# A change to a kernel

A Trainium2 kernel in Tile. Each change is traced through the code before it is run; then its result is given, and at the end why.

## The inputs

From the reference program:

~~~python
D_MODEL = 1024
BATCH = 1
SEQ = 1024
DEPTH = 1
RET_HEADS = 4
RET_DK = 256
RET_DV = 512
RET_CHUNK = 128
RET_QK_W = RET_HEADS * RET_DK
RET_V_W = RET_HEADS * RET_DV
ATT_GROUPS = ((128, 1), (512, 4), (2048, 16))
N_ATT_GROUPS = len(ATT_GROUPS)
ATT_HEADS_PER_GROUP = 4
ATT_HEAD_DIM = 128
ATT_GROUP_W = ATT_HEADS_PER_GROUP * ATT_HEAD_DIM
N_ATT_HEADS = N_ATT_GROUPS * ATT_HEADS_PER_GROUP
REL_BUCKETS = 32
REL_MAX_DIST = 2048
D_FF = 4 * D_MODEL
N_BRANCHES = 2
RMS_EPS = 1e-6
GN_EPS = 1e-5
ROPE_BASE = 10000.0
IN_SIZES = ([RET_QK_W, RET_QK_W, RET_V_W, RET_V_W]
            + [ATT_GROUP_W] * (3 * N_ATT_GROUPS)
            + [D_MODEL] * N_BRANCHES)
IN_COLS = sum(IN_SIZES)
IN_OFFSETS = [sum(IN_SIZES[:i + 1]) for i in range(len(IN_SIZES) - 1)]
kernel_name = "hybrid_retention_dilated_attn_block"
_drawn_inputs = setup_inputs
def setup_inputs(seed: int = 0) -> dict:
    key = jax.random.key(seed)
    ks = jax.random.split(key, 18)
    nrm = jax.random.normal
    f32 = jnp.float32
    return {
        "x": nrm(ks[0], (BATCH, SEQ, D_MODEL), f32),
        "c": nrm(ks[1], (BATCH, D_MODEL), f32),
        "w_ada": nrm(ks[2], (DEPTH, D_MODEL, 6 * D_MODEL), f32) * D_MODEL ** -0.5,
        "b_ada": nrm(ks[3], (DEPTH, 6 * D_MODEL), f32) * 0.02,
        "norm1_g": 1.0 + 0.02 * nrm(ks[4], (DEPTH, D_MODEL), f32),
        "w_in": nrm(ks[5], (DEPTH, D_MODEL, IN_COLS), f32) * D_MODEL ** -0.5,
        "rel_bias": nrm(ks[6], (REL_BUCKETS, N_ATT_HEADS), f32) * 0.5,
        "ret_gn_g": 1.0 + 0.02 * nrm(ks[7], (DEPTH, RET_V_W), f32),
        "ret_gn_b": 0.02 * nrm(ks[8], (DEPTH, RET_V_W), f32),
        "w_ret_out": nrm(ks[9], (DEPTH, RET_V_W, D_MODEL), f32) * RET_V_W ** -0.5,
        "w_att_out": nrm(ks[10], (DEPTH, ATT_GROUP_W, D_MODEL), f32) * ATT_GROUP_W ** -0.5,
        "w_o": nrm(ks[11], (DEPTH, D_MODEL, D_MODEL), f32) * D_MODEL ** -0.5,
        "norm2_g": 1.0 + 0.02 * nrm(ks[12], (DEPTH, D_MODEL), f32),
        "w_ff1": nrm(ks[13], (DEPTH, D_MODEL, D_FF), f32) * D_MODEL ** -0.5,
        "w_ff2": nrm(ks[14], (DEPTH, D_FF, D_MODEL), f32) * D_FF ** -0.5,
        "norm_f_g": 1.0 + 0.02 * nrm(ks[15], (D_MODEL,), f32),
    }
def setup_inputs(seed=0):
    import zlib
    import numpy as np
    out = dict(_drawn_inputs(seed))
    spreads = {}
    factors = {'norm1_g': 5.291,
     'ret_gn_g': 21.418,
     'ret_gn_b': 21.525,
     'norm2_g': 13.749,
     'norm_f_g': 21.063,
     'rel_bias': 14.762}
    for name, (base, spread) in spreads.items():
        noise = np.random.default_rng([zlib.crc32(name.encode()), seed]).standard_normal(out[name].shape)
        drawn = base * np.exp(spread * noise) if base else spread * noise
        out[name] = __import__('jax').numpy.asarray(drawn.astype(out[name].dtype))
    for name, factor in factors.items():
        out[name] = (out[name] * factor).astype(out[name].dtype)
    return out
~~~

## The kernel

This version passes the check below. Parts that the changes do not touch are left out, as marked.

~~~python
import itertools
import math
from contextlib import ExitStack
import numpy as np
import concourse.bass as bass
import concourse.tile as tile
from concourse import mybir
from concourse._compat import with_exitstack
F32 = mybir.dt.float32
F32R = mybir.dt.float32r
AF = mybir.ActivationFunctionType
ALU = mybir.AluOpType
AX = mybir.AxisListType
P = 128
D = 1024
S = 1024
NK = D // P
H = 4
C = 128
# ... lines 20 to 25 left out
QSCALE = 128 ** -0.5
# ... lines 27 to 42 left out
class Steps:
    def __init__(self, nc, pool, depth):
        self.nc, self.pool, self.depth = nc, pool, depth
        self.steps = []
# ... lines 47 to 49 left out
    def add(self, body, loads=(), manual=False):
        self.steps.append((list(loads), body, manual))
    def run(self, pre):
        nc = self.nc
        flat = [ld for loads, _, _ in self.steps for ld in loads]
        raws = {}
        state = {"issued": 0, "used": 0, "hold": len(flat)}
        def issue(hold=None):
            state["hold"] = hold or state["hold"]
            while state["issued"] < min(state["hold"], state["used"] + self.depth):
                i = state["issued"]
                raw = self.pool.tile([P, 1024], F32, tag="raw", name=f"raw{i}")
                src = flat[i][0]
# ... lines 63 to 68 left out
        def prepare(s, room, only=False):
# ... lines 70 to 72 left out
            while len(results[s]) < len(loads):
                prep = loads[len(results[s])][1]
# ... lines 75 to 86 left out
        for s, (loads, body, manual) in enumerate(self.steps):
            prepare(s, len(loads))
            mine = weights_of(s)
            args = [r for r in results[s] if r is not None]
# ... lines 91 to 103 left out
def block_kernel(ctx, tc, io, stop=None, dbg=None):
    nc = tc.nc
    ctx.enter_context(tc.manual_schedule())
    def fv(t):
        return t.bitcast(F32)
    dram = ctx.enter_context(tc.tile_pool(name="dram", bufs=1, space=bass.MemoryType.DRAM))
    cst = ctx.enter_context(tc.tile_pool(name="cst", bufs=1))
    wraw = ctx.enter_context(tc.tile_pool(name="wraw", bufs=3))
    whl = ctx.enter_context(tc.tile_pool(name="whl", bufs=3))
    PS = {}
    def banks(single):
# ... lines 115 to 118 left out
        PS["p"] = PS["ctx"].enter_context(tc.tile_pool(name=f"psum{PS['i']}", bufs=2, space=bass.MemoryType.PSUM,
                                                       reuse_waits="tile"))
        PS["n"] = 8 if single else 4
    banks(True)
    def ps_mm(name):
        return PS["p"].tile([P, 2, 512], F32, tag="mm", bufs=2, name=name)
# ... lines 125 to 136 left out
    steps = Steps(nc, wraw, 3)
    def split_w(raw):
        hi = whl.tile([P, 1024], F32R, tag="wh", name=raw.name + "h")
        lo = whl.tile([P, 1024], F32R, tag="wl", name=raw.name + "l")
# ... lines 141 to 144 left out
    def mm3(outs, w, xs, first, last, skip=False):
# ... lines 146 to 157 left out
    class Blocks:
# ... lines 159 to 163 left out
        def prep(self, *items):
            for q, n in items:
                b11, b12 = self.raw[q, 1][:, :512], self.raw[q, 1][:, 512:]
                b21, b22 = self.raw[q, 2][:, :512], self.raw[q, 2][:, 512:]
                if self.low and self.low[:2] == (q, {"s2": "s1", "s4": "s2"}.get(n)):
                    self.flush()
                if n[0] == "s":
                    if n == "s1":
                        self.s[q] = self.sums(f"{self.name}s{q}")
                    src = self.s[q][:, int(n == "s3")]
                    x, y = {"s1": (b21, b22), "s2": (src, b11), "s3": (b21, b11), "s4": (src, b12)}[n]
                    nc.vector.tensor_add(src, x, y)
                else:
                    src = {"11": b11, "12": b12, "22": b22}[n]
                kind = self.slots.pop(0)
                t = self.place(kind, f"{self.name}w{q}{n}")
                nc.scalar.copy(t[:, :512], src)
                self.flush()
                self.low = q, n, t, src
                self.w[q, n] = t, kind
        def flush(self):
            if self.low:
                _, _, t, src = self.low
# ... lines 187 to 218 left out
        def run(self, items, sums, before=lambda q, n: None, after=lambda q, n: None):
# ... lines 220 to 324 left out
        ps = ps_s(f"pb{g}")[:12, :384]
# ... lines 326 to 328 left out
    def bias_out(g):
        nc.sync.dma_start(brow_d[g], bias_cut(rows, g)[:12])
        for a in range(4):
            src = brow_d[g][4 * g + a:4 * g + a + 1]
# ... lines 333 to 338 left out
    def mod_prep(i):
        def prep(raw):
            nc.vector.scalar_tensor_tensor(raw, raw, 1.0, cb, op0=ALU.mult, op1=ALU.mult,
                                           accum_out=mods[:, i:i + 1])
            nc.vector.tensor_add(mods[:, i:i + 1], mods[:, i:i + 1], vec[:, VC_BADA + i:VC_BADA + i + 1])
# ... lines 344 to 360 left out
    def proj_mm(ps, w, ks=range(NK)):
        outs = ps if isinstance(ps, list) else [ps[:, 0, :], ps[:, 1, :]]
        for k in ks:
            mm3(outs, wk(w, k), hx[k], k == 0, k == NK - 1)
    def proj_gen(ps, w):
        for k in range(NK):
            proj_mm(ps, w, [k])
            yield
    def at(gen, n, call):
        for i, _ in enumerate(gen):
            if i == n:
                call()
            yield
    def drain(gen):
        for _ in gen:
            pass
    def weave(main, n, fill, m, lag=0, rest=True):
        done = 0
        for i, _ in enumerate(main):
            while i >= lag and done * (n - lag) < (i + 1 - lag) * m:
                next(fill, None)
                done += 1
        if rest:
            drain(fill)
    ret_ctx = ExitStack()
    R = {}
    def open_ret():
        x_ctx.close()
        R["p"] = ret_ctx.enter_context(tc.tile_pool(name="ret", bufs=1, reuse_waits="tile"))
# ... lines 390 to 398 left out
    def new_head(h):
        hd["qk"] = R["p"].tile([P, 4, S], F32, tag="qk", name=f"qk{h}")
# ... lines 401 to 418 left out
    qk_d = [[dram.tile([P, S], F32, name=f"qkd{h}{i}") for i in range(4)] for h in range(H)]
    def flat(ps):
        return ps.rearrange("p a b -> p (a b)")
    def wv_prep(raw):
        hi, lo = etile(raw.name + "vh", F32R), etile(raw.name + "vl", F32R)
# ... lines 424 to 426 left out
    def jit_qk(h, c):
        p = R["p"]
        src = hd["qk"][:, :, c * C:(c + 1) * C]
# ... lines 430 to 433 left out
    def s_kt(h, c):
        p = R["p"]
        t = hd["j", c]
        ps = ps_s(f"sT{h}{c}")
# ... lines 438 to 445 left out
                nc.tensor.transpose(pk[:, i, :], hd["qk"][:, 2 + i, c * C:(c + 1) * C], ident)
# ... lines 447 to 455 left out
        if pk is not None:
            kd = ct[:, CS_KDEC + h:CS_KDEC + h + 1]
            kh = p.tile([P, 2, P], F32R, tag="kh", bufs=1, name=f"kh{h}{c}")
            kl = p.tile([P, 2, P], F32R, tag="kl", bufs=1, name=f"kl{h}{c}")
# ... lines 460 to 462 left out
    def v_mm(ps, wv, c, ks=range(NK)):
# ... lines 464 to 470 left out
    def v_first(h):
        def body(ahead, *ws):
            hd["wv"] = list(ws)
            mms = [ps_mm(f"v{h}{i}") for i in range(2)]
            pss = hd["vp"] = [mms[c // 2][:, c % 2, :] for c in range(4)]
            for c in range(4):
                v_mm(pss[c], ws, c, range(4))
                if c == 1 and h > 0:
                    on_T(h - 1, NC - 1)
                    u_final(h - 1, (0, 1))
                    ahead(0)
                    u_final(h - 1, (2, 3))
            ahead(0)
        return body
    def v_rest(h):
        def body(ahead, *ws):
            p = R["p"]
            ws = hd["wv"] + list(ws)
            vh, vl = [], []
            for c in range(0, NC, 2):
                for lst, n in ((vh, "vh"), (vl, "vl")):
                    t = vtile(f"{n}{h}{c}", F32R)
                    lst += [t[:, :DV], t[:, DV:]]
            hd["v"] = list(zip(vh, vl))
            rot = itertools.chain(rotate(h, 0), rotate(h, 1))
            for n, c in enumerate((0, 2, 1, 3, 4, 5, 6, 7)):
# ... lines 497 to 502 left out
                nc.scalar.copy(vh[c], ps)
                nc.vector.tensor_sub(vl[c], ps, fv(vh[c]))
# ... lines 505 to 513 left out
        return body
    def on_T(h, c):
# ... lines 516 to 519 left out
        for e in range(4):
            nc.scalar.copy(hd["on"][e][:, c * C:(c + 1) * C], po[:, e, :])
# ... lines 522 to 529 left out
    def chunk(h, c, ahead, w=None):
# ... lines 531 to 533 left out
        if c % 2 == 0:
            hd["rgw"] = w
            hd["rgp"] = ps_mm(f"rg{h}{c}")
        if c == 6 and h + 1 < H:
            new_head(h + 1)
        ks = range(4 * (c % 2), 4 * (c % 2) + 4)
        vh, vl = hd["v"][c]
        st, sh, sl = R["state"], R["sh"], R["sl"]
        kvs = []
        if c < NC - 1:
            kh, kl = hd["k", c]
            for i in range(2):
                kv = ps_s(f"kv{h}{c}{i}")
                mm3([kv], (kh[:, i, :], kl[:, i, :]), [(vh, vl)], True, True)
                kvs.append(kv)
        proj_mm(hd["rgp"], hd["rgw"], ks[:2])
        for i, kv in enumerate(kvs):
            if c == 0:
                nc.vector.tensor_copy(st[:, i, :], kv)
            else:
                nc.vector.scalar_tensor_tensor(st[:, i, :], st[:, i, :], float(GAMMA[h] ** C), kv,
                                               op0=ALU.mult, op1=ALU.add)
# ... lines 556 to 563 left out
        mm3([po], hd["s", c], [(vh, vl)], c == 0, True)
        if c < NC - 1:
            for i in range(2):
                nc.scalar.copy(sh[:, i, :], st[:, i, :])
                nc.vector.tensor_sub(sl[:, i, :], st[:, i, :], fv(sh[:, i, :]))
# ... lines 569 to 572 left out
        proj_mm(hd["rgp"], hd["rgw"], ks[2:])
# ... lines 574 to 578 left out
        nc.vector.tensor_scalar(gr, ba[:, 1:2], ct[:, CS_QD2 + h:CS_QD2 + h + 1], GN_EPS, op0=ALU.mult, op1=ALU.add)
# ... lines 580 to 582 left out
        nc.vector.tensor_scalar(on, po, ba[:, 0:1], gr, op0=ALU.subtract, op1=ALU.mult)
        hd["o", c] = on
        if c % 2 == 1:
            nc.scalar.activation(hd["srg"][c // 2], flat(hd["rgp"]), AF.Silu)
    def head_tail(h):
        on_T(h, NC - 1)
        u_final(h)
# ... lines 590 to 595 stand in the diff
        ws = slice((k % 2) * 512, (k % 2) * 512 + 512)
        if k == 0:
            av[g] = [ps_s(f"av{g}{c}") for c in range(NC)]
        if g == 0:
            parts = ((hh, 0), (hl, 0), (hh, 1)) if k == 0 else ((hh, 1), (hh, 0), (hl, 0))
# ... lines 601 to 609 left out
        for c in range(NC) if k == NK - 1 else ():
# ... lines 611 to 613 left out
            nc.scalar.copy(o, av[g][c])
            nc.sync.dma_start(va_d[g][c * C:(c + 1) * C], o)
    def split_first(raw):
        hi = whl.tile([P, 1024], F32R, tag="wh", name=raw.name + "h")
        lo = whl.tile([P, 1024], F32R, tag="wl", name=raw.name + "l")
        nc.scalar.copy(hi, raw)
        first["lows"].append(lambda: nc.vector.tensor_sub(lo, raw, fv(hi)))
        return hi, lo
    split_first.weight = True
    def av_first(kk):
        def body(ahead, w):
            for k in (2 * kk, 2 * kk + 1):
                if k == 0:
                    for j, rb in enumerate(first["rb"]):
                        nc.scalar.copy(rb1[:, 512 * j:512 * j + 512], rb)
# ... lines 629 to 642 left out
                if k == NK - 1:
                    ahead(1)
                    nc.sync.dma_start(cs, io["cossin"])
                    nc.sync.dma_start(decay, io["decay"])
        return body
# ... lines 648 to 653 left out
    def sums_of_h(name):
        low = None
        for m in range(4):
# ... lines 657 to 663 left out
            elif name == "t3":
                r = e1
                nc.vector.scalar_tensor_tensor(r, e1, dsh1[:, m:m + 1], o1, op0=ALU.add, op1=ALU.subtract)
            elif name == "t2":
                r = o1
                nc.vector.scalar_tensor_tensor(r, o1, sh, e0, op0=ALU.add, op1=ALU.add)
            else:
                r = o0
                nc.vector.scalar_tensor_tensor(r, o0, sh, o1, op0=ALU.add, op1=ALU.subtract)
# ... lines 673 to 675 left out
            if low:
                nc.vector.tensor_sub(low[0], low[1], fv(low[2]))
            hi, lo = XA[name, m]
            nc.scalar.copy(hi, r)
            low = lo, r, hi
        nc.vector.tensor_sub(low[0], low[1], fv(low[2]))
    def av_step(g, kk):
        def body(w):
            if (g, kk) == (1, 0):
                for m in range(4):
                    nc.sync.dma_start(h12_d[m][:, 0], fv(hh[2 * m][:, 512:]))
                    nc.sync.dma_start(h12_d[m][:, 1], fv(hl[2 * m][:, 512:]))
                sh = mods[:, SH1:SH1 + NK].rearrange("p (m j) -> p m j", j=2)
                nc.vector.tensor_sub(dsh1, sh[:, :, 0], sh[:, :, 1])
            for k in (2 * kk, 2 * kk + 1):
                av_k(g, k, w)
            if g == 1 and kk < 3:
                sums_of_h(("t1", "t3", "t2")[kk])
            if (g, kk) == (1, 3):
                a_load(0, 1)
                a_load(0, 2)
            if (g, kk) == (2, 1):
                BA.prep((0, "11"), (0, "s1"))
            if (g, kk) == (2, 2):
                a_load(1, 1)
# ... lines 701 to 713 stand in the diff
            r = wraw.tile([P, 1024], F32, tag="raw", name=f"wa{q}{part}")
        nc.sync.dma_start(r, src[2 * i + part - 1])
        BA.raw[q, part] = r
    def a_place(kind, name):
        return x4(name, F32R) if kind == "x" else whl.tile([P, 1024], F32R, tag=kind, name=name)
# ... lines 719 to 722 left out
        t = a_two(name)
        return t[:, 0], t[:, 1]
    def a_out(q, n, x, y=None):
        pair = PAIRS[q]
# ... lines 727 to 743 stand in the diff
        sums_of_h("t4")
        sums = [(q, n) for q in range(NA) for n in ORDER][4:]
        while len(BA.slots) > 1:
            BA.prep(sums.pop(0))
# ... lines 748 to 763 left out
    for kk in range(4):
        steps.add(av_first(kk), [(io["w_av"][kk], split_w if kk else split_first)], manual=True)
    for g in (1, 2):
        for kk in range(4):
            steps.add(av_step(g, kk), [wsplit(io["w_av"][4 * g + kk])])
    steps.mark()
    steps.add(queries_keys, manual=True)
    later_mods = [G1 + k for k in range(NK)] + [SH2 + k for k in range(NK)] + \
                 [SC2 + k for k in range(NK)] + [G2 + k for k in range(NK)]
    for h in range(H):
        steps.add(v_first(h), [wsplit(io["w_rv"][4 * h + j]) for j in range(2)], manual=True)
        steps.add(v_rest(h), [(io["w_rv"][4 * h + j], wv_prep) for j in range(2, 4)], manual=True)
        for c in range(NC):
            steps.add((lambda h, c: lambda ahead, *w: chunk(h, c, ahead, *w))(h, c),
                      ([wsplit(io["w_rg"][4 * h + c // 2])] if c % 2 == 0 else []) + [mod_load(later_mods[8 * h + c])],
                      manual=True)
    A = {}
    att_ctx = ExitStack()
    right_ctx = ExitStack()
    def open_att():
        ret_ctx.close()
        r0.close()
        A["r1"] = right_ctx.enter_context(tc.tile_pool(name="right1", bufs=1, side="right", reuse_waits="tile"))
        A["p"] = att_ctx.enter_context(tc.tile_pool(name="att", bufs=1, reuse_waits="tile"))
    def ring(name, dt=F32R):
        return A["p"].tile([P, 1024], dt, tag="ring", bufs=8, name=name)
# ... lines 790 to 803 left out
    def by_blocks(ps, g):
        v = flat(ps)
# ... lines 806 to 816 left out
    SB = {
# ... lines 818 to 821 left out
    def bias_load(pair):
        bt = A["p"].tile([P, 1280], F32, tag="bias", name=f"bias{pair}")
        A["bias"] = bt
        for g in range(3):
            for a in range(2):
                src = bias_d[g][2 * pair + a]
                if g < 2:
                    dst = bt[:, 512 * g + 256 * a:512 * g + 256 * a + 256]
                    off, w = 127, 256
                else:
                    dst = bt[:, 1024 + 128 * a:1024 + 128 * a + 128]
                    off, w = 255, 128
                ap = bass.AP(tensor=src.tensor, offset=src.offset + off, ap=[[383, 128], [1, w]])
                nc.sync.dma_start(dst, ap)
    def bias_of(g, a, full):
        bt = A["bias"]
        if g < 2:
# ... lines 839 to 855 stand in the diff
        t = p.tile([P, GW[g]], F32, tag=f"P{g}", bufs=2, name=f"P{pair}{g}{a}")
        A["P", g, a] = t
        for bank in SB[g]:
            ps = ps_s(f"sc{pair}{g}{a}{bank[0]}")
            col = 0
            cols = []
            for blk in bank:
                n = pslice(g, t, blk)[1] * 128
                mm3([ps[:, col:col + n]], (qh[:, tok(g, blk)], ql[:, tok(g, blk)]),
                    [(kh[:, keys(g, blk)], kl[:, keys(g, blk)])], True, True)
# ... lines 866 to 868 left out
            if all(x[1] == n for x in cols):
# ... lines 870 to 872 left out
                elif g == 1:
# ... lines 874 to 884 left out
    def scores_end(pair, g, a):
        p, t, st = A["p"], A["P", g, a], A["st"]
        if g == 0:
            nc.vector.reduce_max(st[:, g, 0:1, a], t[:, 0:128], axis=AX.X)
            nc.vector.reduce_max(st[:, g, 1:8, a], t[:, 128:].rearrange("p (b x) -> p b x", b=7), axis=AX.X)
        elif g == 1:
            tv = t.rearrange("p (r x) -> p r x", r=4)
            sv = st[:, g].rearrange("p (r n) x -> p r n x", n=2)
            nc.vector.reduce_max(sv[:, :, 0, a], tv[:, :, 0:128], axis=AX.X)
            nc.vector.reduce_max(sv[:, :, 1, a], tv[:, :, 128:384], axis=AX.X)
        else:
            nc.vector.reduce_max(st[:, g, :, a], t.rearrange("p (b x) -> p b x", b=8), axis=AX.X)
        ng = p.tile([P, 8], F32, tag="ng", bufs=2, name=f"ng{pair}{g}{a}")
        nc.vector.tensor_scalar_mul(ng, st[:, g, :, a], -1.0)
        for blk in range(8):
            v = pslice(g, t, blk)[0]
            nc.scalar.activation(v, v, AF.Exp, bias=ng[:, blk:blk + 1], accum_out=st[:, g, blk, 2 + a:3 + a])
    def v_rows(pair, g, j):
        t = va_d[g]
        if g == 0:
            o, ap = 512 * j, [[512, P], [128 * 512, 4], [1, 256]]
        elif g == 1:
            o, ap = 512 * j, [[4 * 512, P], [512, 4], [1, 256]]
# ... lines 908 to 923 stand in the diff
        o = b * 256 + a * 128
        return t[:, o:o + 128]
    def natural(t, g, x):
        if g == 0:
            ap = [[x, P], [P * x, 8], [1, x]]
        elif g == 1:
            ap = [[4 * x, P], [x, 4], [512 * x, 2], [1, x]]
        else:
            ap = [[8 * x, P], [x, 8], [1, x]]
        return bass.AP(tensor=t.tensor, offset=t.offset, ap=ap)
    def blocks(t, g):
        return t.rearrange("p (r n) x -> p r n x", n=2) if g == 1 else t
    def stats_out(pair, g):
        if g == 1:
            A["stn"] = A["p"].tile([P, 3, 8, 4], F32, tag="stn", name=f"stn{pair}")
        d = dram.tile([S, 4], F32, name=f"std{pair}{g}")
        nc.sync.dma_start(natural(d, g, 4), blocks(A["st"][:, g], g))
        nc.sync.dma_start(A["stn"][:, g], natural(d, 0, 4))
    def weights(pair):
# ... lines 943 to 945 left out
        wt = p.tile([P, 3, 8, 2], F32, tag="wt", name=f"wt{pair}")
        pr = p.tile([P, 3, 8, 2], F32, tag="pr", name=f"pr{pair}")
        sm = p.tile([P, 8, 2], F32, tag="ssum", name=f"ssum{pair}")
        wg = p.tile([P, 2, 8, 2], F32, tag="wg", name=f"wg{pair}")
        nc.vector.tensor_max(mx, stn[0][:, :, 0:2], stn[1][:, :, 0:2])
        nc.vector.tensor_max(mx, mx, stn[2][:, :, 0:2])
        for g in range(3):
            nc.vector.tensor_sub(wt[:, g], stn[g][:, :, 0:2], mx)
        nc.scalar.activation(wt, wt, AF.Exp)
        for g in range(3):
            nc.vector.tensor_mul(pr[:, g], wt[:, g], stn[g][:, :, 2:4])
        nc.vector.tensor_add(sm, pr[:, 0], pr[:, 1])
        nc.vector.tensor_add(sm, sm, pr[:, 2])
        nc.vector.reciprocal(sm, sm)
# ... lines 960 to 969 stand in the diff
        for blk in range(8):
            v = pslice(g, t, blk)[0]
            if a == 0:
                nc.vector.tensor_scalar_mul(v, v, w[:, blk, a:a + 1])
            else:
                nc.scalar.mul(v, v, w[:, blk, a:a + 1])
# ... lines 976 to 982 left out
    def pv_tr(pair, g, a, bank):
# ... lines 984 to 990 left out
        nc.scalar.copy(ph[:, :n], pt[:, :n])
        nc.vector.tensor_sub(pl[:, :n], pt[:, :n], fv(ph[:, :n]))
        return ph, pl
    def pv_mm(g, a, bank, pt, acc, seen):
# ... lines 995 to 1001 left out
        for i, q, k, n in runs:
# ... lines 1003 to 1007 left out
            seen.add(bk)
# ... lines 1009 to 1011 left out
    def pv_end(pair, g, a, acc):
        f = flat(acc)
        sumt = A["P", 0, a][:, :1024]
        if g == 0:
            nc.scalar.copy(sumt, f)
# ... lines 1017 to 1020 left out
        if g == 2:
            h = 2 * pair + a
            ah = A["r1"].tile([P, S], F32R, tag="att", bufs=8, name=f"ah{h}")
            al = A["r1"].tile([P, S], F32R, tag="att", bufs=8, name=f"al{h}")
            nc.scalar.copy(ah, sumt)
            nc.vector.tensor_sub(al, sumt, fv(ah))
            A["att", h] = (ah, al)
    def pv(pair, *groups):
# ... lines 1029 to 1031 left out
        def mm(g, a, bank, pt):
            if (g, a) not in accs:
                accs[g, a] = (ps_mm(f"pv{pair}{g}{a}"), set())
# ... lines 1035 to 1043 left out
        for item in items:
            queue.append((*item, pv_tr(pair, *item)))
            yield item is items[2]
            if len(queue) == 3:
                yield mm(*queue.pop(0))
        for item in queue:
            yield mm(*item)
    def weave_pv(main, n, pair, *groups):
        parts, waits = sum(4 * len(PT[g]) for g in groups), 2 * len(groups) + 1
        heavy = max(1.0, (parts - waits) / max(1, n - waits))
        total = parts + waits * (heavy - 1)
        done = share = 0
        for wait in pv(pair, *groups):
            share += heavy if wait else 1
            while done * total < share * n:
                next(main, None)
# ... lines 1060 to 1160 stand in the diff
        nc.vector.scalar_tensor_tensor(a2, mods[:, SC2:SC2 + NK], 1.0, vec[:, VC_N2:VC_N2 + NK],
                                       op0=ALU.add, op1=ALU.mult)
        G["mp"] = mh_ctx.enter_context(tc.tile_pool(name="mp", bufs=1, reuse_waits="tile"))
        sh = mods[:, SH2:SH2 + NK].rearrange("p (m j) -> p m j", j=2)
        nc.vector.tensor_sub(dsh, sh[:, :, 0], sh[:, :, 1])
    def mh(name):
        return G["mh"].tile([P, 512], F32R, tag="mh", bufs=32, name=name)
    def u_prep(h, e):
        def prep(raw):
            if h % 2 == 0:
                r = []
                for j in range(2):
                    s = raw[:, 512 * j:512 * j + 512]
                    hi, lo = mh(f"uh{h}{e}{j}"), mh(f"ul{h}{e}{j}")
                    nc.scalar.copy(hi, s)
                    nc.vector.tensor_sub(lo, s, fv(hi))
                    r.append((hi, lo))
            else:
                hi = A["r1"].tile([P, S], F32R, tag="att", bufs=8, name=f"uh{h}{e}")
                lo = A["r1"].tile([P, S], F32R, tag="att", bufs=8, name=f"ul{h}{e}")
                nc.scalar.copy(hi, raw)
                nc.vector.tensor_sub(lo, raw, fv(hi))
                r = halves(hi, lo)
            G["u", h, e] = r
        return prep
    def k4_mm(ps, w, f, xs, ks=range(4)):
        for k in ks:
            mm3(ps if isinstance(ps, list) else [ps[:, 0, :], ps[:, 1, :]], wk(w, 4 * f + k), xs[k], k == 0, k == 3)
    def att_out_step(j):
# ... lines 1190 to 1195 stand in the diff
                for f in range(2):
                    k4_mm(pss[f], w, f, xs, range(2))
            for f in range(2):
                ps = pss[f]
                k4_mm(ps, w, f, xs, range(2 if j == 0 else 0, 4))
                m = G[1, 2 * j + f]
                nc.vector.tensor_mul(m, m, flat(ps))
        return body
    def ret_out_step(h, j):
        def body(w):
            xs = [G["u", h, e] for e in range(4)]
            for f in range(2):
                i = 2 * j + f
                ps = ps_mm(f"ro{h}{j}{f}")
                k4_mm(ps, w, f, xs)
                m, sg = G[1, i], G[0, i]
                t = G["mp"].tile([P, S], F32, tag="rl", bufs=2, name=f"rt{h}{i}")
                nc.vector.tensor_mul(t, flat(ps), sg)
                (nc.vector if h == H - 1 else nc.gpsimd).tensor_add(m, m, t)
                if h == H - 1:
                    r = []
                    for hf in range(2):
                        s = m[:, 512 * hf:512 * hf + 512]
                        hi, lo = mh(f"mh{i}{hf}"), mh(f"ml{i}{hf}")
                        nc.scalar.copy(hi, s)
                        nc.vector.tensor_sub(lo, s, fv(hi))
                        r.append((hi, lo))
                    G["m", i] = r
            if h == H - 1 and j > 0:
                x1_load(2 * j - 2)
                x1_load(2 * j - 1)
        return body
    behind = []
    for j in range(4):
        steps.add(att_out_step(j), [wsplit(io["w_att_out"][j])] + behind)
        behind = [(u_d[j], u_prep(0, j))]
    for h in range(H):
        for j in range(4):
            steps.add(ret_out_step(h, j), [wsplit(io["w_ret_out"][4 * h + j])] + behind)
            behind = [(u_d[4 * (h + 1) + j], u_prep(h + 1, j))] if h + 1 < H else []
    def x1_load(f, src=None):
        t = G["p"].tile([P, S], F32, tag="g0", bufs=8, name=f"x1{'r' if src else ''}_{f}")
        nc.sync.dma_start(t, (src or io["xT"])[f])
# ... lines 1239 to 1249 left out
    def wo_step(hf, f):
        def body(w):
# ... lines 1252 to 1256 left out
            if (hf, f) in EARLY:
                BF.prep(*EARLY[hf, f])
# ... lines 1259 to 1271 left out
            nc.vector.scalar_tensor_tensor(x, ps, mods[:, G1 + f:G1 + f + 1], x, op0=ALU.mult, op1=ALU.add)
            nc.sync.dma_start(x1_d[f][:, hs], x)
            norm_acc(x, f, f"n2{hf}", G["mp"])
        return body
    x1_d = [dram.tile([P, S], F32, name=f"x1d{f}") for f in range(8)]
# ... lines 1277 to 1280 left out
    def h2_first(ks):
        def low():
            k, t, lo, hi = G.pop("h2low")
            nc.vector.scalar_tensor_tensor(lo, t, mods[:, SH2 + k:SH2 + k + 1], fv(hi), op0=ALU.add, op1=ALU.subtract)
        for k in ks:
            t = G["x1", k][:, :512]
            nc.vector.scalar_tensor_tensor(t, t, a2[:, k:k + 1], G["rb"], op0=ALU.mult, op1=ALU.mult)
# ... lines 1288 to 1295 left out
    for hf in range(2):
        for f in range(8):
            steps.add(wo_step(hf, f), [wsplit(io["w_o"][f])])
    steps.mark()
    M = {}
    NQ = DFF // 256
    a_d = [dram.tile([P, S], F32, name=f"ad{t}") for t in range(2 * NQ)]
    def w1_load(q, part):
        if q < 2:
            t = G["p"].tile([P, 1024], F32, tag="g1", bufs=8, name=f"w1r{q}{part}")
        elif q < 3:
            t = wraw.tile([P, 1024], F32, tag="raw", name=f"w1r{q}{part}")
        else:
            t = G["p"].tile([P, 1024], F32, tag="g0", bufs=8, name=f"w1r{q}{part}")
        nc.sync.dma_start(t, io["w_ff1"][2 * q + part - 1])
        BF.raw[q, part] = t
    def f_place(kind, name):
        if kind[:3] == "att":
            return A["r1"].tile([P, 1024], F32R, tag="att", bufs=8, name=name)
        if kind == "g1":
            return G["p"].tile([P, 1024], F32R, tag="g1", bufs=8, name=name)
# ... lines 1317 to 1336 left out
    def x_split(name, m, src, pool, tag, bufs, k=None):
# ... lines 1338 to 1347 left out
        nc.scalar.activation(hi, src, AF.Identity, bias=sh)
# ... lines 1349 to 1444 left out
    def a_prep(t):
        def prep(raw):
            pool, tag = ((G["p"], "g1"), (A["r1"], "att"))[t // 4 % 2]
            hi = pool.tile([P, S], F32R, tag=tag, bufs=8, name=f"a{t}h")
            lo = pool.tile([P, S], F32R, tag=tag, bufs=8, name=f"a{t}l")
            nc.scalar.copy(hi, raw)
            nc.vector.tensor_sub(lo, raw, fv(hi))
            M["a", t] = (hi, lo)
        return prep
    def ff2(c, j):
        def body(w):
            xs = [halves(*M["a", 4 * c + k]) for k in range(4)]
            for f in range(2):
                i = 2 * j + f
                ps = [ps_s(f"f2{c}{i}{hf}") for hf in range(2)]
                k4_mm(ps, w, f, xs)
                for hf in range(2):
                    x = G["x1", i][:, 512 * hf:512 * hf + 512]
                    nc.vector.scalar_tensor_tensor(x, ps[hf], mods[:, G2 + i:G2 + i + 1], x, op0=ALU.mult, op1=ALU.add)
# ... lines 1464 to 1466 left out
    def last_prep(j):
        def prep(raw):
            for f in range(2):
                src = raw[:, 512 * f:512 * f + 512]
                hi, lo = mh(f"wlh{j}{f}"), mh(f"wll{j}{f}")
                nc.scalar.copy(hi, src)
                nc.vector.tensor_sub(lo, src, fv(hi))
                WL[2 * j + f] = (hi, lo)
        return prep
    def ff2_last(r, j):
        t0, n = RUNS[r]
        hs = slice(t0, t0 + n)
        def body():
            for i in (2 * j, 2 * j + 1):
# ... lines 1481 to 1485 left out
                nc.vector.scalar_tensor_tensor(x, ps, mods[:, G2 + i:G2 + i + 1], x, op0=ALU.mult, op1=ALU.add)
# ... lines 1487 to 1503 left out
        return body
# ... lines 1505 to 1508 left out
    def fin_out(r, tiles):
        t0, n = RUNS[r]
        hs = slice(t0, t0 + n)
        for i in tiles:
# ... lines 1513 to 1515 left out
            nc.vector.scalar_tensor_tensor(o[:, i % 2, :], G["x1", i][:, hs], vec[:, VC_NF + i:VC_NF + i + 1],
                                           G["rb", r], op0=ALU.mult, op1=ALU.mult)
            if i % 2 == 1:
                nc.sync.dma_start(io["out"][i - 1:i + 1].rearrange("f p t -> p f t")[:, :, hs], o)
# ... lines 1520 to 1527 left out
    steps.add(ff1, manual=True)
    behind = [(a_d[t], a_prep(t)) for t in range(4)]
    for c in range(7):
        for j in range(4):
            steps.add(ff2(c, j), [wsplit(io["w_ff2"][4 * c + j])] + behind)
            behind = [(a_d[4 * c + 4 + j], a_prep(4 * c + 4 + j))]
    for r in range(3):
        for j in range(4):
            steps.add(ff2_last(r, j), behind + [(io["w_ff2"][28 + j], last_prep(j))] if r == 0 else [])
            behind = []
    steps.run(startup)
    mh_ctx.close()
    gate_ctx.close()
    right_ctx.close()
    PS["ctx"].close()
def _cols(w):
    k, n = w.shape
    return np.ascontiguousarray(w.reshape(k // P, P, n // P, P).transpose(2, 1, 0, 3)).reshape(n // P, P, -1)
def _pairs(w):
    k, n = w.shape
    t = w.reshape(k // 256, 2, P, n // 256, 2, P).transpose(3, 4, 2, 1, 0, 5)
    return np.ascontiguousarray(t).reshape(n // P, P, -1)
def _k4(w):
    k = w.shape[0]
    t = w.reshape(k // 512, 4, P, 4, 2, P).transpose(0, 3, 2, 4, 1, 5)
    return np.ascontiguousarray(t).reshape(k // 512 * 4, P, 1024)
def _vcols(w, width):
    n = w.shape[1] // width
    kk = 1024 // width
    t = w.reshape(NK // kk, kk, P, n, width).transpose(3, 0, 2, 1, 4)
    return np.ascontiguousarray(t).reshape(n * (NK // kk), P, 1024)
def _vec(v):
    return np.asarray(v).reshape(-1, P).T
def _constants():
# ... lines 1562 to 1564 left out
    ang = inv[:, None] * np.arange(S, dtype=f)[None, :]
    cossin = np.stack([np.cos(ang), np.sin(ang)], axis=1).astype(f)
    cst = np.zeros((P, CS_W), f)
    decay = np.zeros((P, H * C), f)
    cst[:, CS_ID:CS_ID + P] = np.eye(P, dtype=f)
    i = np.arange(C, dtype=np.float64)
    for h in range(H):
# ... lines 1572 to 1592 left out
    return {"cossin": cossin, "cst": cst, "decay": decay, "onehot": onehot.reshape(33, -1)}
def pack(x, c, w_ada, b_ada, norm1_g, w_in, rel_bias, ret_gn_g, ret_gn_b,
         w_ret_out, w_att_out, w_o, norm2_g, w_ff1, w_ff2, norm_f_g):
    A = np.asarray
    w = A(w_in)[0]
    att = w[:, 6144:10752].reshape(1024, 3, 3, 512)
    a = {
        "xT": np.ascontiguousarray(A(x)[0].T).reshape(NK, P, S),
        "c": A(c).reshape(1, D),
        "x": A(x)[0].reshape(NC, P, D),
        "w_ada": np.ascontiguousarray(A(w_ada)[0].T).reshape(48, P, D),
        "vec": np.ascontiguousarray(np.concatenate(
            [_vec(A(norm1_g)[0]), _vec(A(norm2_g)[0]), _vec(A(norm_f_g)), _vec(A(b_ada)[0]),
             _vec(A(ret_gn_g)[0]), _vec(A(ret_gn_b)[0])], axis=1)),
        "rel_bias": A(rel_bias),
        "w_rq": _pairs(w[:, 0:1024]),
# ... lines 1609 to 1615 stand in the diff
        "w_gate2": _pairs(w[:, 12032:12800]),
        "w_ret_out": _k4(A(w_ret_out)[0]),
        "w_att_out": _k4(A(w_att_out)[0]),
        "w_o": _cols(A(w_o)[0]),
        "w_ff1": _pairs(A(w_ff1)[0]),
# ... lines 1621 to 1624 left out
def kernel(**inputs):
# ... lines 1626 to 1629 left out
    arrays, io = {}, {}
    for name, a in packed.items():
        arrays[f"in_{name}_dram"] = a
        io[name] = nc.dram_tensor(f"in_{name}_dram", a.shape, mybir.dt.from_np(a.dtype), kind="ExternalInput").ap()
    io["out"] = nc.dram_tensor("out_0_dram", (NK, P, S), F32, kind="ExternalOutput").ap()
    with tile.TileContext(nc) as tc:
        block_kernel(tc, io)
    r = _run(nc, [arrays], core_ids=[0])
    out = r.results[0]["out_0_dram"].reshape(D, S)
    return np.ascontiguousarray(out.T).reshape(1, S, D)
~~~

## The check

Each version is built for the chip and then run in the instruction-level simulator with its race detector on. The run must end, and the outputs must be finite and agree with the reference within bounds. A version can fail by a data race, a semaphore race, a deadlock, NaN or inf, wrong values, a read of memory that it has not written, or a refusal by the build. The simulator fills memory that was never written with NaN and refuses most reads of bytes that still belong to an earlier tile. Tile gives a tile its slot at its first write; tiles of one tag take their slots in the order in which the code first writes them, while other ready work may be reordered; a deadlock over slots is found when the kernel is built. The race detector takes semaphore waits and drains, with what follows from them, as order. Queue order serves between TensorE's matmuls and transposes, except in the row-tile case below; on another engine it does not order a compute instruction's write after an earlier compute instruction's read, whatever the distance. It also counts as data races, when nothing orders them, two engines on one PSUM bank and 32-partition quadrant, reads included; two matmuls from different row tiles of one tiling mode into one bank and quadrant; and two Pool instructions in which different Q7 cores both read or both write the same 16 partitions, the cores being counted from each operand's start partition. A wait on an engine's compute instruction covers its earlier compute instructions. Most reads of SBUF or PSUM bytes last written under another tensor's name are refused, padding included.

## Change 1, to the kernel above

~~~diff
--- before.py
+++ after.py
@@ -590,6 +590,7 @@
     def wsplit(ap):
         return ap, split_w
     va_d = [dram.tile([S, 512], F32, name=f"vad{g}") for g in range(3)]
+    aq_d = {(p, g, a): dram.tile([P, S], F32, name=f"aqd{p}{g}{a}") for p in range(2) for g in range(3) for a in range(2)}
     h12_d = [dram.tile([P, 2, 512], F32, name=f"h12d{m}") for m in range(4)]
     av = {}
     def av_k(g, k, w):
@@ -701,13 +702,16 @@
                 a_load(1, 2)
                 BA.prep((0, "s3"), (0, "s2"))
         return body
-    PAIRS = [("r", t, h) for h in range(H) for t in "qk"] + [("g", i) for i in range(3)]
-    PAIRS = [PAIRS[i] for i in (0, 1, 8, 2, 3, 9, 4, 5, 10, 6, 7)]
+    r_pairs = [("r", t, h) for h in range(H) for t in "qk"]
+    a_pairs = [("a", g, p) for p in range(2) for g in range(3)]
+    g_pairs = [("g", i) for i in range(3)]
+    PAIRS = [{"r": r_pairs, "a": a_pairs, "g": g_pairs}[i].pop(0) for i in "rargarargarargarr"]
     NA = len(PAIRS)
     OA = {}
     def a_load(q, part):
-        src = io["w_gate2" if PAIRS[q][0] == "g" else f"w_r{PAIRS[q][1]}"]
-        i = PAIRS[q][-1]
+        pair = PAIRS[q]
+        src = io[{"g": "w_gate2", "a": "w_aq"}.get(pair[0]) or f"w_r{pair[1]}"]
+        i = 2 * pair[1] + pair[2] if pair[0] == "a" else pair[-1]
         if q == 0 or q % 2 == 0 and part == 2:
             r = x4(f"wa{q}{part}")
         else:
@@ -727,17 +731,28 @@
         if q not in OA:
             OA[q] = [x4(f"qa{q}{i}") for i in range(2)]
         i, t = int(n[0]) - 1, int(n[1]) - 1
-        o = OA[q][i][:, 512 * t:512 * t + 512]
+        o, view = OA[q][i][:, 512 * t:512 * t + 512], lambda z: z
+        if pair[0] == "a" and pair[1] == 1:
+            o = OA[q][i].rearrange("p (r n i) -> p r n i", r=4, n=2)[:, :, t, :]
+            view = lambda z: z.rearrange("p (i r) -> p r i", r=4)
+        elif pair[0] == "a" and pair[1] == 2:
+            o = OA[q][i].rearrange("p (r i) -> p r i", r=8)[:, :, 64 * t:64 * t + 64]
+            view = lambda z: z.rearrange("p (i r) -> p r i", r=8)
         f = AF.Sigmoid if pair[0] == "g" else AF.Copy
         if y is None:
-            nc.scalar.activation(o, x, f)
+            nc.scalar.activation(o, view(x), f)
         else:
-            (nc.vector.tensor_add if n == "12" else nc.vector.tensor_sub)(o, x, y)
+            (nc.vector.tensor_add if n == "12" else nc.vector.tensor_sub)(o, view(x), view(y))
             if pair[0] == "g":
                 nc.scalar.activation(o, o, f)
         if n in ("12", "21"):
-            nc.sync.dma_start(gate_d[10 + 2 * pair[1] + i] if pair[0] == "g" else
-                              qk_d[pair[2]][2 * (pair[1] == "k") + i], OA[q][i])
+            if pair[0] == "g":
+                dst = gate_d[10 + 2 * pair[1] + i]
+            elif pair[0] == "a":
+                dst = aq_d[pair[2], pair[1], i]
+            else:
+                dst = qk_d[pair[2]][2 * (pair[1] == "k") + i]
+            nc.sync.dma_start(dst, OA[q][i])
     gate_d = [dram.tile([P, S], F32, name=f"gated{i}") for i in range(16)]
     BA = Blocks("qa", XA, ["x"] * 4 + ["wh", "wl"] * 3, lambda kind: True, a_place, a_two, a_temps, a_out)
     def queries_keys(ahead):
@@ -839,17 +854,19 @@
             b = bt[:, 512 * g + 256 * a:512 * g + 256 * a + 256]
             return b if full else b[:, 128:256]
         return bt[:, 1024 + 128 * a:1024 + 128 * a + 128]
-    def att_q(pair, g, a, w, ps, is_q):
-        t = "q" if is_q else "k"
-        hi, lo = ring(f"{t}h{pair}{g}{a}"), ring(f"{t}l{pair}{g}{a}")
+    def q_prep(pair, g, a):
+        def prep(raw):
+            hi, lo = ring(f"qh{pair}{g}{a}"), ring(f"ql{pair}{g}{a}")
+            nc.scalar.mul(hi, raw, QSCALE)
+            nc.vector.scalar_tensor_tensor(lo, raw, QSCALE, fv(hi), op0=ALU.mult, op1=ALU.subtract)
+            A["q", g, a] = (hi, lo)
+        return prep
+    def k_split(pair, g, a, ps):
+        hi, lo = ring(f"kh{pair}{g}{a}"), ring(f"kl{pair}{g}{a}")
         src, h_, l_ = by_blocks(ps, g), shaped(hi, g), shaped(lo, g)
-        if is_q:
-            nc.scalar.mul(h_, src, QSCALE)
-            nc.vector.scalar_tensor_tensor(l_, src, QSCALE, fv(h_), op0=ALU.mult, op1=ALU.subtract)
-        else:
-            nc.scalar.copy(h_, src)
-            nc.vector.tensor_sub(l_, src, fv(h_))
-        A[t, g, a] = (hi, lo)
+        nc.scalar.copy(h_, src)
+        nc.vector.tensor_sub(l_, src, fv(h_))
+        A["k", g, a] = (hi, lo)
     def scores_gen(pair, g, a):
         p = A["p"]
         (qh, ql), (kh, kl) = A["q", g, a], A["k", g, a]
@@ -908,16 +925,19 @@
         else:
             o, ap = 4 * j, [[8 * 512, P], [512, 4], [1, 256]]
         return bass.AP(tensor=t.tensor, offset=t.offset + 512 * o + 256 * pair, ap=ap)
-    def v_prep(pair, g, j):
-        def prep(raw):
+    def v_fetch(pair, g):
+        for j in range(2):
             if g == 0:
                 hi, lo = (A["r1"].tile([P, S], F32R, tag="att", bufs=8, name=f"{n}{pair}{g}{j}") for n in ("vh", "vl"))
             else:
                 hi, lo = ring(f"vh{pair}{g}{j}"), ring(f"vl{pair}{g}{j}")
-            nc.scalar.copy(hi, raw)
-            nc.vector.tensor_sub(lo, raw, fv(hi))
+            nc.sync.dma_start(fv(lo).rearrange("p (a b) -> p a b", a=4), v_rows(pair, g, j))
             A["v", g, j] = (hi, lo)
-        return prep
+    def v_split(g):
+        for j in range(2):
+            hi, lo = A["v", g, j]
+            nc.scalar.copy(hi, fv(lo))
+            nc.vector.tensor_sub(lo, fv(lo), fv(hi))
     def vblk(g, blk, a, i):
         j, b = (blk % 2, blk // 2) if g == 1 else (blk // 4, blk % 4)
         t = A["v", g, j][i]
@@ -960,10 +980,11 @@
         for g in range(3):
             nc.vector.tensor_mul(wt[:, g], wt[:, g], sm)
         A["w", 0] = wt[:, 0]
+        ds = [dram.tile([S, 2], F32, name=f"wtd{pair}{g}") for g in (1, 2)]
         for g in (1, 2):
-            d = dram.tile([S, 2], F32, name=f"wtd{pair}{g}")
-            nc.sync.dma_start(natural(d, 0, 2), wt[:, g])
-            nc.sync.dma_start(blocks(wg[:, g - 1], g), natural(d, g, 2))
+            nc.sync.dma_start(natural(ds[g - 1], 0, 2), wt[:, g])
+        for g in (1, 2):
+            nc.sync.dma_start(blocks(wg[:, g - 1], g), natural(ds[g - 1], g, 2))
             A["w", g] = wg[:, g - 1]
     def pscale(g, a):
         t, w = A["P", g, a], A["w", g]
@@ -1060,101 +1081,92 @@
                 done += 1
         drain(main)
     combos = [(g, a) for g in range(3) for a in range(2)]
-    def att_step(pair, i, is_q):
+    def att_step(pair, i):
         g, a = combos[i]
         def body(*args):
-            w = args[-1]
-            ps = ps_mm(f"aq{pair}{i}{is_q}")
-            gen = proj_gen(ps, w)
-            if i == 0 and pair == 0 and is_q:
+            ps = ps_mm(f"ak{pair}{i}")
+            gen = proj_gen(ps, args[-1])
+            if i > 0:
+                last = combos[i - 1]
+                weave(gen, NK, scores_gen(pair, *last), len(SB[last[0]]), lag=2)
+            elif pair == 0:
                 for _ in range(4):
                     next(gen)
                 on_T(H - 1, NC - 1)
                 drain(gen)
                 u_final(H - 1)
                 open_att()
-            elif i == 0 and pair == 1:
-                gg = 1 if is_q else 2
-                weave_pv(at(gen, 5, args[0]), NK - 1, 0, gg)
-            elif i > 0 and is_q:
-                last = combos[i - 1]
-                weave(gen, NK, scores_gen(pair, *last), len(SB[last[0]]), lag=2)
+                args[0](3)
             else:
-                drain(gen)
-            if i == 0 and is_q:
+                weave_pv(at(gen, 3, lambda: v_split(2)), NK - 1, 0, 2)
+            if i == 0:
                 A["st"] = A["p"].tile([P, 3, 8, 4], F32, tag="st", name=f"st{pair}")
                 bias_load(pair)
-            if i > 0 and not is_q:
-                scores_end(pair, *combos[i - 1])
-                if combos[i - 1] == (1, 1):
+            k_split(pair, g, a, ps)
+            if i > 0:
+                scores_end(pair, *last)
+                if last == (1, 1):
                     stats_out(pair, 1)
-            att_q(pair, g, a, w, ps, is_q)
         return body
     def cover_step(pair, n):
         i = 4 * pair + n
-        def body(*args):
+        def body(w):
             ps = ps_mm(f"gate0{i}")
-            gen = proj_gen(ps, args[-1])
+            gen = proj_gen(ps, w)
             if n == 0:
+                v_fetch(pair, 0)
                 weave(gen, 6, scores_gen(pair, *combos[-1]), len(SB[2]), lag=2, rest=False)
                 drain(gen)
                 scores_end(pair, *combos[-1])
                 stats_out(pair, 2)
+                v_split(0)
             elif n == 1:
-                drain(at(gen, 5, lambda: weights(pair)))
+                v_fetch(pair, 1)
+                drain(at(gen, 6, lambda: weights(pair)))
             elif n == 2:
                 for a in range(2):
                     pscale(0, a)
                 for j in range(4):
                     gen = at(gen, 3 + j, (lambda j: lambda: pscale(1 + j // 2, j % 2))(j))
                 drain(gen)
+            elif n == 3:
+                v_fetch(pair, 2)
+                weave_pv(at(gen, 4, lambda: v_split(1)), NK - 1, pair, 0)
             else:
-                weave_pv(at(gen, 4, args[0]), NK - 1, pair, 0)
-            if n == 3:
+                weave_pv(gen, NK - 1, pair, 1)
+            if n >= 3:
                 t = A["r1"].tile([P, S], F32, tag="att", bufs=8, name=f"g0{i}s")
             else:
                 t = ring(f"g0{i}s", F32)
             nc.scalar.activation(t, flat(ps), AF.Sigmoid)
-            nc.sync.dma_start(gate_d[i], t)
+            nc.sync.dma_start(gate_d[8 if n == 4 else i], t)
         return body
-    def v_loads(pair, g):
-        return [(v_rows(pair, g, j), v_prep(pair, g, j)) for j in range(2)]
     for pair in range(2):
         for i, (g, a) in enumerate(combos):
-            for is_q, src in ((True, io["w_aq"]), (False, io["w_ak"])):
-                more = v_loads(0, 1 if is_q else 2) if i == 0 and pair == 1 else []
-                steps.add(att_step(pair, i, is_q), [wsplit(src[g * 4 + 2 * pair + a])] + more,
-                          manual=i == 0 and pair == 1)
-        for n in range(4):
-            steps.add(cover_step(pair, n), (v_loads(pair, 0) if n == 3 else []) + [wsplit(io["w_gate"][4 * pair + n])], manual=n == 3)
+            steps.add(att_step(pair, i),
+                      ([(aq_d[pair, *combos[i - 1]], q_prep(pair, *combos[i - 1]))] if i > 0 else []) +
+                      [wsplit(io["w_ak"][g * 4 + 2 * pair + a])], manual=i == pair == 0)
+        for n in range(5 - pair):
+            more = [(aq_d[pair, *combos[-1]], q_prep(pair, *combos[-1]))] if n == 0 else []
+            steps.add(cover_step(pair, n), more + [wsplit(io["w_gate"][8 if n == 4 else 4 * pair + n])])
     G = {}
     gate_ctx = ExitStack()
     mh_ctx = ExitStack()
-    def gate_step(b, i):
-        def body(*args):
-            w = args[-1]
-            ps = ps_mm(f"gate{b}{i}")
-            if i == 0:
-                weave_pv(at(proj_gen(ps, w), 5, args[0]), NK - 1, 1, 1, 2)
-                att_ctx.close()
-                G["p"] = gate_ctx.enter_context(
-                    tc.tile_pool(name="gates", bufs=1, side="right", reuse_waits="tile"))
-            else:
-                proj_mm(ps, w)
-            t = G["p"].tile([P, S], F32, tag=f"g{b}", bufs=8, name=f"g{b}{i}")
-            nc.scalar.activation(t, flat(ps), AF.Sigmoid)
-            G[b, i] = t
-            for j in (2, 3, 4, 5) if i == 0 else (6, 7):
-                gate_load(1, j)
-            if i == 1:
-                open_mh()
-        return body
+    def gate_step(w):
+        ps = ps_mm("gate9")
+        weave_pv(at(proj_gen(ps, w), 3, lambda: v_split(2)), NK - 1, 1, 1, 2)
+        att_ctx.close()
+        G["p"] = gate_ctx.enter_context(tc.tile_pool(name="gates", bufs=1, side="right", reuse_waits="tile"))
+        t = G["p"].tile([P, S], F32, tag="g1", bufs=8, name="g11")
+        nc.scalar.activation(t, flat(ps), AF.Sigmoid)
+        G[1, 1] = t
+        for j in (0, 2, 3):
+            gate_load(1, j)
+        open_mh()
     def gate_load(b, j):
         G[b, j] = G["p"].tile([P, S], F32, tag=f"g{b}", bufs=8, name=f"g{b}{j}")
         nc.sync.dma_start(G[b, j], gate_d[8 * b + j])
-    for i in range(2):
-        steps.add(gate_step(1, i), [wsplit(io["w_gate"][8 + i])] + (v_loads(1, 1) + v_loads(1, 2) if i == 0 else []),
-                  manual=i == 0)
+    steps.add(gate_step, [wsplit(io["w_gate"][9])])
     def open_mh():
         hpool_ctx.close()
         G["mh"] = mh_ctx.enter_context(tc.tile_pool(name="mh", bufs=1, reuse_waits="tile"))
@@ -1190,6 +1202,8 @@
         def body(w):
             xs = [halves(*A["att", h]) for h in range(4)]
             for i in (2 * j, 2 * j + 1):
+                if j < 2:
+                    gate_load(1, i + 4)
                 gate_load(0, i)
             pss = [ps_mm(f"ao{j}{f}") for f in range(2)]
             if j == 0:
@@ -1609,7 +1623,7 @@
         "w_rk": _pairs(w[:, 1024:2048]),
         "w_rv": _vcols(w[:, 2048:4096], 512),
         "w_rg": _cols(w[:, 4096:6144]),
-        "w_aq": _cols(att[:, :, 0].reshape(1024, 1536)),
+        "w_aq": _pairs(att[:, :, 0].reshape(1024, 1536)),
         "w_ak": _cols(att[:, :, 1].reshape(1024, 1536)),
         "w_av": _vcols(att[:, :, 2].reshape(1024, 1536), 512),
         "w_gate": _cols(w[:, 10752:12032]),
~~~

### Trace

1. The hunks in order.
- `aq_d`: 12 new DRAM tiles [P, S], keyed (p, g, a).
- `PAIRS`, `a_load`: 17 block pairs instead of 11. Kind "a" reads `w_aq` at `2 * pair[1] + pair[2]`; tags x4 and "raw".
- `a_out`: strided views for groups 1 and 2; result sent to `aq_d`.
- `att_q` is split into `q_prep` (from raw, tag "ring") and `k_split` (from PSUM "mm").
- `v_prep` becomes `v_fetch` (DMA into lo) and `v_split(g)` (hi, then lo in place); tags "att" and "ring", 8 slots each.
- `weights`: two DRAM tiles are made first, the stores precede the loads.
- `att_step`, `cover_step`: one step per combo; pair 0 has five covers; the `v_split` calls sit inside weaves.
- `gate_step`: one step, gate 9; gates 0, 2, 3 are loaded there, and 4 to 7 in `att_out_step`.
- `pack`: `w_aq` through `_pairs`.

2. Pair list. "rargarargarargarr" has r at places 1, 3, 6, 8, 11, 13, 16, 17 (8), a at 2, 5, 7, 10, 12, 15 (6) and g at 4, 9, 14 (3). The lists hold 8, 6 and 3, so every pop succeeds and `NA` is 17. The last q is 16, even as 10 was, so the raw/x4 alternation ends alike.

3. Weight index. `_pairs` on 1536 columns gives 12 tiles, tile 2i+out covering columns 128(2i+out). For kind "a", i = 2g+p, so part 1 or 2 is tile 4g+2p+a with a = part-1. The old source was `src[g * 4 + 2 * pair + a]`. Equal. `dst = aq_d[pair[2], pair[1], i]` is (p, g, a), the key that the loads use.

4. Query layout. For g=1, `natural` says token = 512n + 4i + r, with column block (r n). `a_out` writes `[:, :, t, :]` of "p (r n i)" from "p (i r) -> p r i": half t is n, 512 = 128*4. For g=2, token = 8i + r; half t supplies i = 64t..64t+63. Both agree with `natural` and `v_rows`. `by_blocks`, which lays out the keys, is left out beyond its first line. The operands remain 4-byte on ScalarE and VectorE. The DMA follows "12" for i=0 and "21" for i=1, as before.

5. Can `q_prep` run before `open_att()` creates `A["p"]`? The first step with an aq load is pair 0, i=1. The step before it is manual and calls `args[0](3)` only after `open_att()`. The loop of `Steps.run` is partly left out; the printed ordering fits.

6. Ring slots. Combos take q hi/lo and k hi/lo. With q(i) prepared early, q(i-1), k(i-1), q(i), k(i) make 8 of 8, and scores(i-1) is issued before `k_split` of i. In the covers, V of group 1 takes 4, V lo of group 2 takes 2, and the gate staging one at a time. No count exceeds 8. On "att", pair 1 has four attention outputs plus four V tiles, then `g07s` after the group 0 product, which frees V. No cycle is visible.

7. Gates. `gate_d[8]` is written by cover 4 of pair 0 and read by `gate_load(1, 0)`. Gate 9 is computed; 10 to 15 come from the g pairs. `att_out_step(0)` uses 0 and 1, step 1 uses 2 and 3, and 4 to 7 are loaded in j=0 and j=1, ahead of j=2 and 3. Eight "g1" tiles for eight slots. The name `gate04` occurs twice (pair 0 n=4, pair 1 n=0); whether the builder minds is not shown.

8. `v_split` for group 0: `v_fetch(pair, 0)` and `v_split(0)` are both in cover 0, the product in cover 3. Closed. Group 1: fetched in cover 1, split at index 4 inside cover 3, whose weave is `pair, 0`. Its product is in cover 4 for pair 0 and in `gate_step` for pair 1. Any unfinished part of that generator is finished by `drain(main)`. Closed.

9. Group 2 of pair 0: fetched in cover 3, so only lo is written, by DMA. The split is in pair 1's step 0: `weave_pv(at(gen, 3, lambda: v_split(2)), NK - 1, 0, 2)`. The weave itself multiplies group 2. Is the split emitted before the first product?
- `at` calls at i == 3, which is the fourth `next(main)`.
- `pv` emits a transpose and yields per item; once `len(queue) == 3` it evaluates `mm(*queue.pop(0))`, so the product is emitted before that yield returns.
- `PT` is left out. Group 2 has 8 blocks of 128 columns, and 4 fit in a bank, so L = `len(PT[2])` = 2 is the natural value.
- L=2, n=7: parts 8, waits 3, heavy = 5/4, total = 8.75.
- Item 0: share 1, bound 7. 0 < 7, done 1; 8.75 stops.
- Item 1: share 2, bound 14. 8.75 < 14, done 2; 17.5 stops.
- Item 2 yields True: share 3.25, bound 22.75. 17.5 < 22.75, done 3; 26.25 stops.
- The queue holds three, so `pv` resumes and emits the product of item 0. Main has reached only i = 0, 1, 2.
- Next share 4.25, bound 29.75: 26.25 < 29.75, done 4, i = 3, and `v_split(2)` is emitted now, one product late.

10. Does another `PT` length rescue it? L=3: heavy 2.25, total 15.75, item 2 bound 29.75, done 2. L=4: heavy 3.25, total 22.75, bound 36.75, done 2. Larger L advances main no further, and L=1 has no `items[2]`. Could there be extra yields in the omitted part of `pv`? `parts` is 4 per bank entry, for two heads with one transpose and one product each, which accounts for the yields printed. No early extra one fits.

11. What the early product reads. `vblk` takes `A["v", g, j][i]`, set by `v_fetch` to (hi, lo). `hi` was made by `ring(f"vh{pair}{g}{j}")` and its first writer is `nc.scalar.copy(hi, fv(lo))` in `v_split`. At the product it has no writer and no slot of its own; ring bytes there belong to earlier tiles or were never written. `lo` holds unsplit V, which alone would also spoil the three-term product. Tile derives waits from accesses already traced, so the later copy cannot become this read's producer.

12. `gate_step` for pair 1 uses the same index 3, with groups 1 then 2. Group 1 was split in cover 3, and eight group 1 items precede group 2: with `PT[1]` of 4 banks, parts 24, heavy 9.5 and total 66.5, the two waits ending the group 1 heads lift share far past 3*66.5/7 = 28.5 before the first group 2 product. Only pair 1's step 0 is affected.

13. Other places: in `weights`, both stores precede both loads on separate DRAM tiles, each load depending on its own store. `v_split` rewrites lo in place over exactly the same bytes. The DMA into `fv(lo)` gives F32 bytes, rounded later by VectorE, whose output is F32R; whether the builder checks the earlier DMA writer is not shown.

14. Weighing. The product of item 0 in pair 1's step 0 is traced before the only writer of `vh02*`, for every possible `PT[2]` length and independent of timing. The layouts, slots and gates close. Expected is a refused read of a tile without written data, at the build or in the simulator. A build refusal under another heading or wrong values are the lesser alternatives.

Verdict before the run: it reads memory that it has not written, or goes out of bounds (chance of passing: 10 in 100).

### Result

The version read memory that it had not written, or went out of bounds.

~~~text
RuntimeError: Attempt to read data for sbuf tensor vh020_8599 (id: 982) accessed memory that's potentially conflicting with
  - vl010_8404 (line 804, id: 966)
~~~

## Trying a fix

Steps 9 to 11 already found this. `vh020` is the high half of V for pair 0, group 2, j 0, read before `v_split(2)` writes it; `vl010` is the group 1 low half from `ring`, matching freed bytes. The split must precede the first group 2 product.

~~~diff
--- before.py
+++ after.py
@@ -1099,5 +1099,5 @@
                 args[0](3)
             else:
-                weave_pv(at(gen, 3, lambda: v_split(2)), NK - 1, 0, 2)
+                weave_pv(at(gen, 0, lambda: v_split(2)), NK - 1, 0, 2)
             if i == 0:
                 A["st"] = A["p"].tile([P, 3, 8, 4], F32, tag="st", name=f"st{pair}")
~~~

At the first item `done * total` is 0, below a share of 1 times 7, so the first `next(main)` traces the split before any group 2 product, whatever `PT[2]` holds. The ring then needs four group 1 tiles, whose readers in cover 4 are traced earlier, and four group 2 tiles: eight at most. The split in `gate_step` comes in time by step 12. What remains is a fault further on that this read hid, in `gate_step` or the values. Chance of passing: 77 in 100.

The patched version passed the check.

The run confirms that index 0 suffices and that nothing further on was hidden; the patched version was not run on a chip. It cures the fault and keeps the woven split, giving up only its later place. Two phrases mislead: "matching freed bytes", since the refused bytes still belonged to `vl010`, and "eight at most", which counts V tiles alone, though `q_prep` also draws on `ring`. `v_fetch` still publishes `hi` unwritten, and `gate_step` still relies on index 3.

## Why change 1 failed

The deciding rule is the checker's: it refuses most reads of bytes that still belong to an earlier tile, this product's among them. A tile gets its slot at its first write, so a product traced before that write has no bytes of its own to read.

Before the change, `prepare(s, len(loads))` ran ahead of the body, and `v_prep` published the pair only after writing both halves.

A chip would be harmed: by the code, the product multiplies another tile's bytes, and `lo` still holds unsplit V.

The trace in hindsight. The verdict was right. Step 9 decided it, and step 11 named the unwritten operand. Step 1 says that the `v_split` calls sit inside weaves; `v_split(0)` does not, since cover 0 calls it plainly after its weave, `drain(gen)`, `scores_end` and `stats_out`. Recounted, the arithmetic of steps 9 and 10 holds for the bank counts assumed.

Steps 9 and 10 rest on a guess for `PT` and on left-out lines of `pv`; the call at index 0 needs no such guess. Step 12 rests on `PT[1]` of four and on where the waits fall. The patched version keeps index 3 in `gate_step` and passed, which bears out its conclusion that only pair 1's step 0 is affected, though not its count. Step 5 rests on the left-out loop of `Steps.run` and step 4 on `by_blocks`; the pass bears out both conclusions.

The patched version settles the doubts on the repeated name `gate04` (step 7) and the DMA into `fv(lo)` (step 13): it has both.

To carry over. When a preparation step moves into a woven generator at a fixed index, count the generator's advances before the first consumer is emitted, above all if the tile is already published while only one of its halves is written.
